# One transformer block: modulated norm, gated two-branch attention, convolutional gated feed-forward

A Trainium2 kernel in Tile, and a series of changes to it. Each change is traced through the code, then its result is given.

The kernel runs 256 tokens through a modulated norm, latent and windowed attention with output gates, an output projection, and a gated feed-forward with a short convolution. `Weights` streams an fp32 weight block through rotating `raw`, `whi` and `wlo` slots and splits it into a high and a low part, and `mm3` or `mm3t` issues three matmuls into a PSUM bank. Generators in `bg["gen"]` compute the modulation vectors in the background: `pump` advances only the first of them, while `need` and `drain` force completion. SBUF pools open and close by phase, with `hp`, `blk`, `atc` and `wp2` on the right side, and slot waits and data dependencies, tracked per tile, order the engines.

## The inputs

The reference program's inputs, by name, type and shape:

~~~text
x: float32 [1, 256, 2048]
c: float32 [1, 2048]
w_ada: float32 [1, 2048, 12288]
b_ada: float32 [1, 12288]
g_pre_mix: float32 [1, 2048]
g_post_mix: float32 [1, 2048]
w_in: float32 [1, 2048, 8000]
g_q_lat: float32 [1, 768]
w_uq: float32 [1, 768, 3072]
g_kv_lat: float32 [1, 512]
w_ukv: float32 [1, 512, 4096]
rel_bias: float32 [32, 32]
sinks: float32 [1, 32]
w_o: float32 [1, 2048, 2048]
g_pre_ffn: float32 [1, 2048]
g_post_ffn: float32 [1, 2048]
w_up: float32 [1, 2048, 11264]
conv_w: float32 [1, 3, 11264]
conv_b: float32 [1, 11264]
w_down: float32 [1, 5632, 2048]
~~~

## The kernel

This version passes the check below.

~~~python
import math
from contextlib import ExitStack
import numpy as np
import concourse.bass as bass
import concourse.tile as tile
from concourse import mybir
from concourse._compat import with_exitstack
F32 = mybir.dt.float32
F32R = mybir.dt.float32r
AF = mybir.ActivationFunctionType
ALU = mybir.AluOpType
P = 128
D = 2048
T = 256
KC = D // P
DFF = 5632
NF = DFF // P
EPS = 1e-6
NEG = -1e30
KGS = [2, 2, 4, 4, 4]
NEARLY = 8
WT = 1024
USTR = 384
NBLK = 24
@with_exitstack
def block_kernel(ctx: ExitStack, tc: tile.TileContext, a, out: bass.AP):
    nc = tc.nc
    pe, act, dve, pool = nc.tensor, nc.scalar, nc.vector, nc.gpsimd
    PS = bass.MemoryType.PSUM
    const = ctx.enter_context(tc.tile_pool(name="const", bufs=1))
    dram = ctx.enter_context(tc.tile_pool(name="dram", bufs=1, space=bass.MemoryType.DRAM))
    hp_ctx = ExitStack()
    hp = hp_ctx.enter_context(tc.tile_pool(name="hp", bufs=16, side="right"))
    w_ctx = ExitStack()
    W = {"pool": w_ctx.enter_context(tc.tile_pool(name="wp1", bufs=1)), "n": (5, 5, 5)}
    psp = ctx.enter_context(tc.tile_pool(name="psp", bufs=1, space=PS))
    PSN = {"mm": 3, "sc": 2, "tp": 2, "o": 1}
    def bank(tag):
        return psp.tile([P, 512], F32, tag=tag, bufs=PSN[tag], name="bk_" + tag)
    S = {}
    turn = {"i": 0}
    def bank2():
        turn["i"] += 1
        return bank("sc" if turn["i"] % 5 in (2, 4) else "mm")
    bg = {"gen": [], "rate": 0.0, "due": 0.0}
    def pump(n=None):
        if n is None:
            bg["due"] += bg["rate"]
        else:
            bg["due"] = n
        while bg["due"] >= 1.0 and bg["gen"]:
            bg["due"] -= 1.0
            if next(bg["gen"][0], "end") == "end":
                bg["gen"].pop(0)
    def drain():
        pump(1e9)
        bg["due"] = 0.0
    done = []
    def need(rows):
        while not any(r is rows for r in done):
            pump(1)
    def load_raw(src, w, W=W):
        raw = W["pool"].tile([P, WT], F32, tag="raw", bufs=W["n"][0], name="raw")
        W["last"] = nc.sync.dma_start(raw[:, :w], src)
        return raw
    def load_bg(src, w):
        if "bg" not in W:
            return load_raw(src, w)
        raw = W["bg"].tile([P, WT], F32, tag="raw2", bufs=4, name="raw2")
        W["last"] = nc.sync.dma_start(raw[:, :w], src)
        return raw
    class Weights:
        def __init__(self, src, w, step=WT, W=W):
            self.step = step
            self.parts = []
            for o in range(0, w, step):
                n = min(step, w - o)
                raw = load_raw(src[:, o:o + n], n, W)
                hi = W["pool"].tile([P, WT], F32R, tag="whi", bufs=W["n"][1], name="whi")
                lo = W["pool"].tile([P, WT], F32R, tag="wlo", bufs=W["n"][2], name="wlo")
                act.copy(hi[:, :n], raw[:, :n])
                W["i"] = W.get("i", 0) + 1
                eng = pool if W["i"] % W.get("nth", 10**9) == 0 else dve
                eng.tensor_tensor(lo[:, :n], raw[:, :n], hi[:, :n].bitcast(F32), op=ALU.subtract)
                self.parts.append((hi, lo))
                pump()
        def cut(self, o, width=P):
            hi, lo = self.parts[o // self.step]
            o %= self.step
            return hi[:, o:o + width], lo[:, o:o + width]
    def mm3(o, w, x, start, stop):
        (wh, wl), (xh, xl) = w, x
        pe.matmul(o, wh, xh, start=start, stop=False)
        pe.matmul(o, wh, xl, start=False, stop=False)
        pe.matmul(o, wl, xh, start=False, stop=stop)
    def mm3t(o, w, x, half, start, stop):
        (wh, wl), (xh, xl) = w, x
        ch, cl = xh[:, half * P:half * P + P], xl[:, half * P:half * P + P]
        pe.matmul(o, ch, wh, start=start, stop=False)
        pe.matmul(o, ch, wl, start=False, stop=False)
        pe.matmul(o, cl, wh, start=False, stop=stop)
    def split_pair(src, pl, tag, bufs):
        hi = pl.tile([P, 512], F32R, tag=tag, bufs=bufs, name=tag + "_hi")
        lo = pl.tile([P, 512], F32R, tag=tag, bufs=bufs, name=tag + "_lo")
        act.copy(hi, src)
        dve.tensor_tensor(lo, src, hi.bitcast(F32), op=ALU.subtract)
        return [(hi[:, j * T:j * T + T], lo[:, j * T:j * T + T]) for j in range(2)]
    blk_ctx = ExitStack()
    atc = blk_ctx.enter_context(tc.tile_pool(name="atc", bufs=1, side="right"))
    blkp = blk_ctx.enter_context(tc.tile_pool(name="blk", bufs=NBLK, side="right"))
    xp_ctx = ExitStack()
    xp = xp_ctx.enter_context(tc.tile_pool(name="xp", bufs=1))
    def const_load(name, shape, eng=None, pl=const):
        t = pl.tile(shape, F32, name="c_" + name)
        (eng or pool).dma_start(t, a[name])
        return t
    cT = const_load("cT", [P, KC], nc.sync)
    xT = xp.tile([P, KC, T], F32, name="xT")
    for i in range(4):
        nc.sync.dma_start(xT[:, 4 * i:4 * i + 4, :], a["xT"][:, 4 * i:4 * i + 4, :])
    ident = const_load("ident", [P, P])
    ones = const.tile([P, P], F32, name="ones")
    pool.memset(ones, 1.0)
    epst = const.tile([P, 1], F32, name="epst")
    pool.memset(epst, EPS)
    bada = const_load("b_adaT", [P, 6 * KC])
    gcol = const_load("gcol", [P, 2 * KC + 6 + 4])
    G_MIX, G_FFN, G_Q, G_KV = 0, KC, 2 * KC, 2 * KC + 6
    def ctile(name, shape):
        return atc.tile(shape, F32, name="c_" + name)
    perm = ctile("perm", [P, P])
    cosT = ctile("cosT", [P, T])
    sinT = ctile("sinT", [P, T])
    sink6 = ctile("sink6", [P, 16, 6])
    cmask = ctile("cmask", [P, T])
    relb = ctile("rel_bias", [32, 32])
    identh = atc.tile([P, P], F32, name="identh")
    pool.tensor_scalar(identh, ident, 0.5, None, op0=ALU.mult)
    csil = const.tile([P, KC], F32, name="csil")
    cth = const.tile([P, KC], F32, name="cth")
    act.activation(cth, cT, AF.Tanh, scale=0.5)
    dve.tensor_scalar(cth, cth, 0.5, 0.5, op0=ALU.mult, op1=ALU.add)
    dve.tensor_tensor(csil, cth, cT, op=ALU.mult)
    cpad = const.tile([P, KC, 32], F32, name="cpad")
    dve.memset(cpad, 0.0)
    dve.tensor_copy(cpad[:, :, 0:1], csil.rearrange("p (k o) -> p k o", o=1))
    ps_ss = bank("tp")
    for k in range(0, KC, 2):
        sq = xp.tile([P, 2, T], F32, tag="sq", bufs=2, name="sq")
        act.activation(sq, xT[:, k:k + 2, :], AF.Square)
        for i in range(2):
            pe.matmul(ps_ss[:, :T], ones, sq[:, i, :], start=(k + i == 0), stop=(k + i == KC - 1))
    rstd = xp.tile([P, T], F32, name="rstd")
    act.activation(rstd, ps_ss[:, :T], AF.Sqrt, scale=1.0 / D, bias=epst)
    dve.reciprocal(rstd, rstd)
    for k in range(KC):
        dve.tensor_tensor(xT[:, k, :], xT[:, k, :], rstd, op=ALU.mult)
    def ada_gen(src, width, rows, col, on_pe, share=10**9):
        nj = KC // src.shape[0]
        w = 4 * width
        n = src.shape[0]
        acc = None
        ps = bank(on_pe) if on_pe else None
        for t in range(n):
            raw = load_bg(src[t], nj * w)
            for i in range(nj):
                j = t * nj + i
                if on_pe and t % share != share - 1:
                    for g in range(4):
                        o = i * w + g * width
                        pe.matmul(ps[32 * g:32 * g + 32, :width], cpad[:, j, :], raw[:, o:o + width],
                                  start=(j == 0), stop=(j == KC - 1))
                    continue
                r = raw[:, i * w:i * w + w]
                if acc is None:
                    acc = const.tile([P, WT], F32, tag="acc", bufs=1, name="acc")
                    dve.tensor_scalar(acc[:, :w], r, csil[:, j:j + 1], None, op0=ALU.mult)
                else:
                    dve.scalar_tensor_tensor(acc[:, :w], r, csil[:, j:j + 1], acc[:, :w], op0=ALU.mult, op1=ALU.add)
            yield
        if acc is not None:
            ps = ps if on_pe else bank("tp")
            for g in range(4):
                pe.matmul(ps[32 * g:32 * g + 32, :width], ones[:, :32], acc[:, g * width:g * width + width],
                          start=not on_pe, stop=True)
        act.copy(rows[:, col:col + width], ps[:, :width])
    rows1 = const.tile([P, 512], F32, name="rows1")
    rows2 = const.tile([P, 512], F32, name="rows2")
    s1 = const.tile([P, KC], F32, name="s1")
    sh1 = const.tile([P, KC], F32, name="sh1")
    hs = [None] * KC
    def early_gen(kg, k0, s):
        w = s * 64
        rows = rows2
        yield from ada_gen(a["w_ada1"][kg], w, rows, 0, "sc", 2 if kg else 10**9)
        nb = w // P
        ps = bank("tp")
        for b in range(nb):
            pe.matmul(ps[:, 4 * b:4 * b + 4], rows[:, b * P:(b + 1) * P], ident[:, 0:P:32], start=True, stop=True)
        pv = ps[:, :4 * nb].rearrange("p (b g) -> p g b", g=4)
        bs = bada[:, KC + k0:KC + k0 + s].rearrange("p (g b) -> p g b", g=2)
        s1v = s1[:, k0:k0 + s].rearrange("p (g b) -> p g b", g=2)
        dve.scalar_tensor_tensor(s1v, pv[:, 0:2, :], 1.0, bs, op0=ALU.add, op1=ALU.add)
        dve.tensor_tensor(s1[:, k0:k0 + s], s1[:, k0:k0 + s], gcol[:, G_MIX + k0:G_MIX + k0 + s], op=ALU.mult)
        dve.tensor_tensor(sh1[:, k0:k0 + s].rearrange("p (g b) -> p g b", g=2), pv[:, 2:4, :],
                          bada[:, k0:k0 + s].rearrange("p (g b) -> p g b", g=2), op=ALU.add)
        for k in range(k0, k0 + s, 2):
            for kk in (k, k + 1):
                ht = xT[:, kk, :]
                dve.tensor_scalar(ht, ht, s1[:, kk:kk + 1], sh1[:, kk:kk + 1], op0=ALU.mult, op1=ALU.add)
            hs[k:k + 2] = split_pair(xT[:, k:k + 2, :].rearrange("p a b -> p (a b)"), hp, "h", 16)
    s2 = const.tile([P, KC], F32, name="s2")
    sh2 = const.tile([P, KC], F32, name="sh2")
    def gate_gen(which, rows):
        for half in range(2):
            yield from ada_gen(a["w_ada2"][which][half], T, rows, half * T, None)
        done.append(rows)
    def cols_gen(which, dst, bofs):
        rows = rows2
        yield from gate_gen(which, rows)
        ps = bank("tp")
        for b in range(4):
            pe.matmul(ps[:, 4 * b:4 * b + 4], rows[:, b * P:(b + 1) * P], ident[:, 0:P:32], start=True, stop=True)
        dve.tensor_tensor(dst.rearrange("p (g b) -> p g b", b=4), ps[:, 0:16].rearrange("p (b g) -> p g b", g=4),
                          bada[:, bofs:bofs + KC].rearrange("p (g b) -> p g b", b=4), op=ALU.add)
        if dst is s2:
            dve.tensor_scalar(s2, s2, 1.0, None, op0=ALU.add)
            dve.tensor_tensor(s2, s2, gcol[:, G_FFN:G_FFN + KC], op=ALU.mult)
    skew = [dram.tile([8, P, T], F32, name=f"skew{i}") for i in range(4)]
    def toeplitz():
        oh = blkp.tile([P, 512], F32, tag="blk", name="oh")[0:32, :USTR]
        negm = blkp.tile([P, 512], F32, tag="blk", name="negm")[0:32, :USTR]
        with tc.issue_after(W["last"].ins):
            for t, n in ((relb, "rel_bias"), (oh, "onehot"), (negm, "negm"), (perm, "perm"), (cosT, "cosT"),
                         (sinT, "sinT"), (sink6, "sink6"), (cmask, "cmask")):
                nc.sync.dma_start(t, a[n])
        psu = bank("tp")
        pe.matmul(psu[0:32, :USTR], relb, oh, start=True, stop=True)
        ud = blkp.tile([P, 512], F32, tag="blk", name="ud")[0:32, :USTR]
        dve.tensor_tensor(ud, negm, psu[0:32, :USTR], op=ALU.add)
        for kv in range(4):
            r = ud[8 * kv:8 * kv + 8, :]
            nc.sync.dma_start(skew[kv], bass.AP(tensor=r.tensor, offset=r.offset + 127, ap=[r.ap[0], [-1, P], [1, T]]))
    NPAIR = 8 + (NEARLY // 2) * 3
    pairs = [None] * NPAIR
    k0s = np.cumsum([0] + KGS[:-1]).tolist()
    def early_z(kg, hooks):
        s, k0 = KGS[kg], k0s[kg]
        nblk = 2048 // (s * P)
        order = []
        for i in range(NPAIR):
            order += [("kr", 6)] if i == 6 else [("vs", 7), ("vs2", 7)] if i == 7 else [(0, i), (1, i)]
        src = a["w_in1"][kg]
        b = None
        for off in range(0, len(order), nblk):
            n = min(nblk, len(order) - off)
            w = n * P * s
            wt = Weights(src[:, off * P * s:off * P * s + w], w, WT if n == nblk else n * P * (s // 2))
            for u in range(n):
                what, i = order[off + u]
                if what in (0, "kr", "vs"):
                    b = bank("mm")
                if what == "vs":
                    for half in range(2):
                        for kk in range(s):
                            mm3t(b[:, half * T:half * T + T], wt.cut(kk * n * P + u * P, 2 * P), hs[k0 + kk], half,
                                 kk == 0, kk == s - 1)
                elif what != "vs2":
                    c0 = T if what == 1 else 0
                    for kk in range(s):
                        mm3(b[:, c0:c0 + T], wt.cut(kk * n * P + u * P), hs[k0 + kk], kk == 0, kk == s - 1)
                if what in (1, "kr", "vs2"):
                    wd = T if i == 6 else 2 * T
                    if kg == 0:
                        pairs[i] = blkp.tile([P, 512], F32, tag="blk", name="pair")
                        act.copy(pairs[i][:, :wd], b[:, :wd])
                    else:
                        dve.tensor_tensor(pairs[i][:, :wd], pairs[i][:, :wd], b[:, :wd], op=ALU.add)
                    if i in hooks:
                        hooks[i]()
    W["bg"] = xp
    bg["gen"] = [early_gen(0, 0, KGS[0])]
    drain()
    for kg in range(len(KGS) - 1):
        bg["gen"] = [early_gen(kg + 1, k0s[kg + 1], KGS[kg + 1])]
        nz = (15 + 3 * NEARLY) * P * KGS[kg] / WT
        bg["rate"] = KC * 256 * KGS[kg + 1] / WT / nz * 1.4
        early_z(kg, {})
        drain()
    del W["bg"]
    xp_ctx.close()
    at_ctx = ExitStack()
    at = at_ctx.enter_context(tc.tile_pool(name="at", bufs=2, reuse_waits="tile"))
    def lat(first, n, width, gofs, tag):
        npair = n // 2
        ps = bank("tp")
        for i in range(npair):
            sq = at.tile([P, 512], F32, tag="tmp", name="sq2")
            act.activation(sq, pairs[first + i], AF.Square)
            for j in range(2):
                pe.matmul(ps[:, :T], ones, sq[:, j * T:j * T + T], start=(i + j == 0), stop=(i == npair - 1 and j == 1))
        r = at.tile([P, T], F32, tag="ropet", bufs=2, name="rl")
        act.activation(r, ps[:, :T], AF.Sqrt, scale=1.0 / width, bias=epst)
        dve.reciprocal(r, r)
        res = []
        for i in range(npair):
            pr = pairs[first + i]
            for j in range(2):
                v = pr[:, j * T:j * T + T]
                dve.scalar_tensor_tensor(v, v, gcol[:, gofs + 2 * i + j:gofs + 2 * i + j + 1], r, op0=ALU.mult, op1=ALU.mult)
            res += split_pair(pr, blkp, "blk", NBLK)
        return res
    def rope(src, dst):
        ps = bank("tp")
        pe.matmul(ps[:, :T], perm, src, start=True, stop=True)
        t = at.tile([P, T], F32, tag="ropet", bufs=2, name="ropet")
        dve.tensor_tensor(t, src, cosT, op=ALU.mult)
        t2 = at.tile([P, T], F32, tag="ropet", bufs=2, name="ropet2")
        dve.tensor_tensor(t2, ps[:, :T], sinT, op=ALU.mult)
        pool.tensor_tensor(dst, t, t2, op=ALU.add)
    cqn, ckn = [], []
    krp = atc.tile([P, 2, T], F32, name="krp")
    ksp = atc.tile([P, 4, 2, T], F32, name="ksp")
    def latents():
        krr = at.tile([P, T], F32, tag="ropeq", bufs=3, name="krr")
        rope(pairs[6][:, :T], krr)
        pool.memset(krp, 0.0)
        pool.tensor_copy(krp[0:64, 0, :], krr[0:64, :])
        pool.tensor_copy(krp[64:128, 1, :], krr[64:128, :])
        pool.memset(ksp, 0.0)
        for kv in range(4):
            src = pairs[5][(kv % 2) * 64:(kv % 2) * 64 + 64, (kv // 2) * T:(kv // 2) * T + T]
            act.mul(ksp[0:64, kv, 0, :], src, 0.125)
            act.mul(ksp[64:128, kv, 1, :], src, 0.125)
        cqn.extend(lat(0, 6, 768, G_Q, "cq"))
        ckn.extend(lat(3, 4, 512, G_KV, "ck"))
    MLA_SCALE = 192.0 ** -0.5
    mixs = [None] * 8
    mx2 = []
    zt = {}
    def late_z(n):
        b = bank("mm")
        for j in range(2):
            wt = Weights(a["w_in2"][2 * n + j], 2048)
            for k in range(KC):
                mm3(b[:, j * T:j * T + T], wt.cut(k * P), hs[k], k == 0, k == KC - 1)
        p = blkp.tile([P, 512], F32, tag="blk", name="pair")
        act.copy(p, b)
        zt.setdefault(NEARLY // 2 + n // 3, []).append(p)
    ropes = {}
    projs = {}
    def pair_proj(i):
        def two(src, xs, scale, tag):
            n = len(xs)
            wt = Weights(src, 2 * n * P, n * P)
            b = bank("mm")
            for j in range(2):
                for k in range(n):
                    mm3(b[:, j * T:j * T + T], wt.cut((j * n + k) * P), xs[k], k == 0, k == n - 1)
            r = at.tile([P, 512], F32, tag=tag, name=tag)
            if scale is None:
                act.copy(r, b)
            else:
                act.mul(r, b, scale)
            return r
        qn = two(a["w_uqn"][i], cqn, MLA_SCALE, "qn")
        if i % 2 == 0:
            qr0 = two(a["w_uqr"][i // 2], cqn, MLA_SCALE, "tmp")
            for j in range(2):
                ropes[i + j] = at.tile([P, T], F32, tag="ropeq", bufs=3, name="qr")
                rope(qr0[:, j * T:j * T + T], ropes[i + j])
        kn = two(a["w_ukv"][i][:, :1024], ckn, None, "kn")
        wt = Weights(a["w_ukv"][i][:, 1024:], 1024)
        b = bank("mm")
        for half in range(2):
            for k in range(4):
                mm3t(b[:, half * T:half * T + T], wt.cut(k * T, T), ckn[k], half, k == 0, k == 3)
        vt = at.tile([P, 512], F32, tag="vt", name="vt")
        act.copy(vt, b)
        projs[i] = (qn, ropes[i], kn, vt)
    def step(h):
        qn, qr, kn, vt = projs[h // 2]
        e = h % 2
        kv = h // 4
        zp = zt[h // 2]
        vst = pairs[7]
        bias = at.tile([P, 2, T], F32, tag="bias", name="bias")
        pool.dma_start(bias, skew[kv][2 * (h % 4):2 * (h % 4) + 2].rearrange("h p b -> p h b"))
        qs = zp[0][:, e * T:e * T + T]
        tg = zp[1 + e]
        act.activation(tg, tg, AF.Tanh, scale=0.5)
        sm = at.tile([P, 3, 384], F32, tag="sm", bufs=2, name="sm")
        mx = at.tile([P, 6], F32, tag="mx", name="mx")
        for i in range(3):
            sc = bank("sc")
            for c0, c1, q0, kw in ((0, P, 0, P), (P, 384, P, T)):
                if i == 0:
                    qsl = slice(e * T + q0, e * T + q0 + P)
                    pe.matmul(sc[:, c0:c1], qn[:, qsl], kn[:, e * T:e * T + kw], start=True, stop=False)
                    pe.matmul(sc[:, c0:c1], qr[:, q0:q0 + P], krp[:, e, :kw], start=False, stop=True)
                else:
                    pe.matmul(sc[:, c0:c1], qs[:, q0:q0 + P], ksp[:, kv, i - 1, :kw], start=True, stop=True)
            bt = cmask if i == 0 else bias[:, i - 1, :]
            for j, (c0, c1, b0) in enumerate(((0, P, P), (P, 384, 0))):
                col = 2 * i + j
                dve.tensor_tensor_reduce(sm[:, i, c0:c1], sc[:, c0:c1], bt[:, b0:T], 1.0, sink6[:, h, col:col + 1],
                                         op0=ALU.add, op1=ALU.max, accum_out=mx[:, col:col + 1])
        nm = at.tile([P, 6], F32, tag="nm", name="nm")
        dve.tensor_scalar(nm, mx, -1.0, None, op0=ALU.mult)
        es = at.tile([P, 6], F32, tag="es", name="es")
        dve.tensor_tensor(es, sink6[:, h, :], nm, op=ALU.add)
        act.activation(es, es, AF.Exp)
        den = at.tile([P, 6], F32, tag="den", name="den")
        for i in range(3):
            for j, (c0, c1) in enumerate(((0, P), (P, 384))):
                col = 2 * i + j
                act.activation(sm[:, i, c0:c1], sm[:, i, c0:c1], AF.Exp, bias=nm[:, col:col + 1],
                               accum_out=den[:, col:col + 1])
        dve.tensor_tensor(den, den, es, op=ALU.add)
        dve.reciprocal(den, den)
        dg = at.tile([P, 6, P], F32, tag="dg", bufs=1, name="dg")
        for col in range(6):
            if col in (2, 3):
                act.mul(dg[:, col, :], identh, den[:, col:col + 1])
            else:
                dve.tensor_scalar(dg[:, col, :], identh, den[:, col:col + 1], None, op0=ALU.mult)
        ob = bank("o")
        for i in range(3):
            tp = bank("tp")
            for c, col in ((0, 0), (1, 1), (2, 1)):
                pe.matmul(tp[:, c * P:c * P + P], sm[:, i, c * P:c * P + P], dg[:, 2 * i + col, :], start=True, stop=True)
            pT = at.tile([P, 384], F32, tag="pT", bufs=2, name="pT")
            act.copy(pT, tp[:, :384])
            if i == 0:
                o = ob[:, 0:T]
                vv = [vt[:, t * T + e * P:t * T + e * P + P] for t in range(2)]
            else:
                o = ob[64 * (i - 1):64 * i, T:2 * T]
                vv = [vst[:, t * T + kv * 64:t * T + kv * 64 + 64] for t in range(2)]
            pe.matmul(o, vv[0], pT[:, 0:T], start=True, stop=False)
            pe.matmul(o[:, P:T], vv[1], pT[:, T:384], start=False, stop=True)
        tm = at.tile([P, 512], F32, tag="tmp", name="tm")
        dve.scalar_tensor_tensor(tm, tg, 1.0, ob, op0=ALU.add, op1=ALU.mult)
        if e == 0:
            mixs[h // 2] = blkp.tile([P, 512], F32, tag="blk", name="mix")
        pool.tensor_tensor(mixs[h // 2][:, e * T:e * T + T], tm[:, 0:T], tm[:, T:512], op=ALU.add)
    warm = const.tile([P, 1], F32, name="warm")
    bg["gen"] = [gate_gen(0, rows1), cols_gen(2, s2, 4 * KC), cols_gen(1, sh2, 3 * KC)]
    bg["rate"] = 0.6
    early_z(len(KGS) - 1, {3: toeplitz, 8: latents, 14: lambda: pair_proj(0)})
    for i in range(NEARLY // 2):
        zt[i] = pairs[8 + 3 * i:11 + 3 * i]
    bg["rate"] = 0.8
    W["nth"] = 10**9
    late = list(range((16 - NEARLY) // 2 * 3))
    nlate = len(late)
    for i in range(8):
        if i < 7:
            pair_proj(i + 1)
        step(2 * i)
        step(2 * i + 1)
        while late and nlate - len(late) < (i + 1) * nlate / 6.5:
            late_z(late.pop(0))
        if not late:
            for m in range(len(mx2) // 2, i + 1):
                mx2.extend(split_pair(mixs[m], hp, "h", 16))
    need(rows1)
    act.activation(warm, mixs[7][:, :1], AF.Sqrt, scale=0.0, bias=epst)
    at_ctx.close()
    blk_ctx.close()
    w2_ctx = ExitStack()
    W2 = {"pool": w2_ctx.enter_context(tc.tile_pool(name="wp2", bufs=1, side="right", reuse_waits="tile")),
          "n": (4, 6, 6)}
    W["nth"] = 10**9
    wo_ctx = ExitStack()
    wo = wo_ctx.enter_context(tc.tile_pool(name="wo", bufs=1, reuse_waits="tile"))
    x1 = wo.tile([P, 2, D], F32, name="x1")
    yg = wo.tile([P, 2, D], F32, name="yg")
    for t in range(2):
        nc.sync.dma_start(x1[:, t, :], a["x"][t * P:(t + 1) * P, :])
    ssq = const.tile([P, 2, 4], F32, name="ssq")
    def down(src, nk, xs, rows, b_name, g_name, yt, ssq_t, pl, nlast, hook=None):
        for g in range(4):
            gs = slice(g * 512, g * 512 + 512)
            gate = pl.tile([P, 512], F32, tag="gt", bufs=2, name="gate")
            nc.sync.dma_start(gate, a[b_name][:, gs])
            gpost = pl.tile([P, 512], F32, tag="gt", bufs=2, name="gpost")
            nc.sync.dma_start(gpost, a[g_name][:, gs])
            bs = [bank2() for _ in range(2)]
            nkt = nk // 4
            for kt in range(nkt):
                if g < 3 or kt < nkt - nlast:
                    wt = Weights(src[g * nkt + kt], 2048)
                    for kk in range(4):
                        k = 4 * kt + kk
                        for t in range(2):
                            mm3t(bs[t], wt.cut(kk * 512, 512), xs[k], t, k == 0, k == nk - 1)
                elif kt == nkt - nlast:
                    wts = [Weights(src[g * nkt + q], 2048) for q in range(kt, nkt)]
                    if hook:
                        hook()
                    for t in range(2):
                        for k in range(4 * kt, nk):
                            mm3t(bs[t], wts[k // 4 - kt].cut(k % 4 * 512, 512), xs[k], t, k == 0, k == nk - 1)
                if kt == max(0, nkt - nlast - 1):
                    if g == 0:
                        need(rows)
                    sel = pl.tile([P, P], F32, tag="sel", bufs=1, name="sel")
                    pool.tensor_copy(sel, ident[:, 32 * g:32 * g + 1].broadcast_to([P, P]))
                    ps = bank("tp")
                    pe.matmul(ps, sel, rows, start=True, stop=True)
                    dve.tensor_tensor(gate, gate, ps, op=ALU.add)
                    pool.tensor_tensor(gate, gate, gpost, op=ALU.mult)
            for t in range(2):
                sqd = pl.tile([P, 512], F32, tag="sqd", bufs=1, name="sqd")
                act.activation(sqd, bs[t], AF.Square, accum_out=ssq_t[:, t, g:g + 1])
                dve.tensor_tensor(yt(t, g), bs[t], gate, op=ALU.mult)
    def row_rstd(dst, ssum):
        act.activation(dst, ssum, AF.Sqrt, scale=1.0 / D, bias=epst)
        dve.reciprocal(dst, dst)
    bg["rate"] = 0.6
    up0 = []
    down(a["w_o"], KC, mx2, rows1, "b_gt1", "g_post_mix", lambda t, g: yg[:, t, g * 512:g * 512 + 512], ssq, wo, 2,
         lambda: up0.extend(Weights(a["w_up"][q * NF], 2048, W=W2) for q in range(2)))
    drain()
    r1 = const.tile([P, 2], F32, name="r1")
    ss1 = const.tile([P, 2], F32, name="ss1")
    x1d = dram.tile([T, D], F32, name="x1d")
    ss2 = const.tile([P, 2, 4], F32, name="ss2")
    r2 = const.tile([P, 2], F32, name="r2")
    ss2s = const.tile([P, 2], F32, name="ss2s")
    dg2 = wo.tile([P, 2, P], F32, name="dg2")
    for t in range(2):
        dve.tensor_reduce(ss1[:, t:t + 1], ssq[:, t, :], axis=mybir.AxisListType.X, op=ALU.add)
        row_rstd(r1[:, t:t + 1], ss1[:, t:t + 1])
        for g in range(4):
            sl = slice(g * 512, g * 512 + 512)
            dve.scalar_tensor_tensor(x1[:, t, sl], yg[:, t, sl], r1[:, t:t + 1], x1[:, t, sl], op0=ALU.mult, op1=ALU.add)
            sqd = wo.tile([P, 512], F32, tag="sqd", bufs=1, name="sqd")
            act.activation(sqd, x1[:, t, sl], AF.Square, accum_out=ss2[:, t, g:g + 1])
        dve.tensor_reduce(ss2s[:, t:t + 1], ss2[:, t, :], axis=mybir.AxisListType.X, op=ALU.add)
        row_rstd(r2[:, t:t + 1], ss2s[:, t:t + 1])
        dve.tensor_scalar(dg2[:, t, :], ident, r2[:, t:t + 1], None, op0=ALU.mult)
    h2 = []
    for k in range(0, KC, 2):
        b = bank("mm")
        for j in range(2):
            for t in range(2):
                pe.matmul(b[:, j * T + t * P:j * T + t * P + P], x1[:, t, (k + j) * P:(k + j + 1) * P], dg2[:, t, :],
                          start=True, stop=True)
        ht = wo.tile([P, 512], F32, tag="gt", bufs=2, name="ht")
        act.activation(ht[:, :T], b[:, :T], AF.Identity, scale=s2[:, k:k + 1], bias=sh2[:, k:k + 1])
        dve.tensor_scalar(ht[:, T:], b[:, T:], s2[:, k + 1:k + 2], sh2[:, k + 1:k + 2], op0=ALU.mult, op1=ALU.add)
        h2.extend(split_pair(ht, hp, "h", 16))
    for t in range(2):
        nc.sync.dma_start(x1d[t * P:(t + 1) * P, :], x1[:, t, :])
    wo_ctx.close()
    w_ctx.close()
    W.update(W2)
    ff = ctx.enter_context(tc.tile_pool(name="ff", bufs=1, reuse_waits="tile"))
    gs = []
    up_ctx = ExitStack()
    up = up_ctx.enter_context(tc.tile_pool(name="up", bufs=2, reuse_waits="tile"))
    cw = up.tile([P, 4, 2 * NF], F32, name="cw", bufs=1)
    pool.dma_start(cw, a["convT"])
    bg["gen"] = [gate_gen(3, rows2)]
    bg["rate"] = 0.6
    for j in range(NF):
        e = j % 2
        if e == 0:
            us = [up.tile([P, 512], F32, tag=f"u{q}", name="u") for q in range(2)]
        bs = [bank2()[:, :T] for q in range(2)]
        if j == 0:
            wts = up0
            for k in range(KC):
                for q in range(2):
                    mm3(bs[q], wts[q].cut(k * P), h2[k], k == 0, k == KC - 1)
        for q in range(2):
            fblk = q * NF + j
            o = bs[q]
            if j:
                wt = Weights(a["w_up"][fblk], 2048)
                for k in range(KC):
                    mm3(o, wt.cut(k * P), h2[k], k == 0, k == KC - 1)
            u = us[q][:, e * T:e * T + T]
            act.activation(u, o, AF.Identity, scale=cw[:, 2, fblk:fblk + 1], bias=cw[:, 3, fblk:fblk + 1])
            dve.scalar_tensor_tensor(u[:, 1:], o[:, :T - 1], cw[:, 1, fblk:fblk + 1], u[:, 1:], op0=ALU.mult, op1=ALU.add)
            dve.scalar_tensor_tensor(u[:, 2:], o[:, :T - 2], cw[:, 0, fblk:fblk + 1], u[:, 2:], op0=ALU.mult, op1=ALU.add)
        if e == 1:
            sa = up.tile([P, 512], F32, tag="sa", bufs=1, name="sa")
            act.activation(sa, us[0], AF.Silu)
            if j == NF - 1:
                act.activation(warm, sa[:, :1], AF.Sqrt, scale=0.0, bias=epst)
            pool.tensor_tensor(sa, sa, us[1], op=ALU.mult)
            gs.extend(split_pair(sa, ff, "g", NF))
    drain()
    up_ctx.close()
    fin = ctx.enter_context(tc.tile_pool(name="fin", bufs=1, reuse_waits="tile"))
    x2 = [[hp.tile([P, 512], F32, tag="h", name="x2") for g in range(4)] for t in range(2)]
    y2 = [[hp.tile([P, 512], F32, tag="h", name="y2") for g in range(4)] for t in range(2)]
    for t in range(2):
        for g in range(4):
            nc.sync.dma_start(x2[t][g], x1d[t * P:(t + 1) * P, g * 512:g * 512 + 512])
    ssq2 = const.tile([P, 2, 4], F32, name="ssq2")
    down(a["w_down"], NF, gs, rows2, "b_gt2", "g_post_ffn", lambda t, g: y2[t][g], ssq2, fin, 3)
    r3 = const.tile([P, 2], F32, name="r3")
    ss3 = const.tile([P, 2], F32, name="ss3")
    for t in range(2):
        dve.tensor_reduce(ss3[:, t:t + 1], ssq2[:, t, :], axis=mybir.AxisListType.X, op=ALU.add)
        row_rstd(r3[:, t:t + 1], ss3[:, t:t + 1])
        for g in range(4):
            sl = slice(g * 512, g * 512 + 512)
            dve.scalar_tensor_tensor(y2[t][g], y2[t][g], r3[:, t:t + 1], x2[t][g], op0=ALU.mult, op1=ALU.add)
            nc.sync.dma_start(out[t * P:(t + 1) * P, sl], y2[t][g])
    w2_ctx.close()
    hp_ctx.close()
def _consts():
    pos = np.arange(T, dtype=np.float32)
    inv = (np.float32(10000.0) ** (-np.arange(0, 64, 2, dtype=np.float32) / np.float32(64))).astype(np.float32)
    ang = (pos[None, :] * inv[:, None]).astype(np.float32)
    cosT = np.tile(np.cos(ang), (4, 1)).astype(np.float32)
    sinT = np.tile(np.sin(ang), (4, 1)).astype(np.float32)
    perm = np.zeros((P, P), np.float32)
    for b in (0, 64):
        for i in range(32):
            perm[b + 32 + i, b + i] = -1.0
            perm[b + i, b + 32 + i] = 1.0
    q = np.arange(P)[:, None]
    k = np.arange(P)[None, :]
    cmask = np.concatenate([np.zeros((P, P)), np.where(k <= q, 0.0, NEG)], 1).astype(np.float32)
    n = np.arange(128)
    large = 16 + (np.log(np.maximum(n, 1).astype(np.float32) / np.float32(16)) / np.float32(math.log(8.0))
                  * np.float32(16)).astype(np.int32)
    bucket = np.where(n < 16, n, np.minimum(large, 31))
    onehot = np.zeros((32, USTR), np.float32)
    negm = np.full((32, USTR), NEG, np.float32)
    for d in range(128):
        onehot[bucket[d], 255 - d] = 1.0
        negm[:, 255 - d] = 0.0
    return dict(cosT=cosT, sinT=sinT, perm=perm, cmask=cmask, onehot=onehot, negm=negm,
                ident=np.eye(P, dtype=np.float32))
def _early_cols():
    r = np.arange
    cols = [r(0, 1280), r(3392, 3648), r(1280, 1344), r(1280, 1344), r(3648, 3904)]
    for i in range(NEARLY // 2):
        cols.append(_step_cols(i))
    return np.concatenate(cols)
def _step_cols(i):
    r = np.arange
    h0, h1 = 2 * i, 2 * i + 1
    return np.concatenate([r(1344 + P * h0, 1344 + P * h0 + 2 * P),
                           r(3904 + P * h0, 3904 + P * h0 + P), r(5952 + P * h0, 5952 + P * h0 + P),
                           r(3904 + P * h1, 3904 + P * h1 + P), r(5952 + P * h1, 5952 + P * h1 + P)])
def _blocks(w, cols):
    return w[:, cols].reshape(w.shape[0] // P, P, len(cols)).transpose(1, 0, 2)
def _layout(i):
    c_ = np.ascontiguousarray
    L = {}
    x = i["x"].reshape(T, D)
    L["x"] = c_(x)
    L["xT"] = c_(x.T.reshape(KC, P, T).transpose(1, 0, 2))
    L["cT"] = c_(i["c"].reshape(KC, P).T)
    wa = i["w_ada"].reshape(D, 6 * D)
    ba = i["b_ada"].reshape(6, D)
    L["b_adaT"] = c_(ba.reshape(6 * KC, P).T)
    k0 = 0
    w1, wi = [], []
    win = i["w_in"].reshape(D, 8000)
    early = _early_cols()
    for s in KGS:
        sc = wa[:, D + k0 * P:D + (k0 + s) * P]
        sh = wa[:, k0 * P:(k0 + s) * P]
        m = np.concatenate([sc, sh], 1)
        nj = WT // (s * 256)
        w1.append(m.reshape(KC // nj, nj, P, s * 256).transpose(0, 2, 1, 3).reshape(KC // nj, P, WT))
        m = win[k0 * P:(k0 + s) * P][:, early]
        nblk = 2048 // (s * P)
        parts = []
        for o in range(0, len(early), nblk * P):
            b = m[:, o:o + nblk * P]
            parts.append(b.reshape(s, P, b.shape[1]).transpose(1, 0, 2).reshape(P, -1))
        wi.append(np.concatenate(parts, 1))
        k0 += s
    for g in range(len(KGS)):
        L[f"w_ada1_{g}"] = c_(w1[g])
        L[f"w_in1_{g}"] = c_(wi[g])
    L["w_in2"] = c_(np.stack([_blocks(win, _step_cols(j)[b * P:(b + 1) * P]).reshape(P, 2048)
                              for j in range(NEARLY // 2, 8) for b in range(6)]))
    for n, j in enumerate((2, 3, 4, 5)):
        L[f"w_ada2_{n}"] = c_(wa[:, j * D:(j + 1) * D].reshape(KC, P, 4, 2, T).transpose(3, 0, 1, 2, 4).reshape(2, KC, P, WT))
    L["b_gt1"] = c_(np.broadcast_to(ba[2], (P, D)))
    L["b_gt2"] = c_(np.broadcast_to(ba[5], (P, D)))
    L["g_post_mix"] = c_(np.broadcast_to(i["g_post_mix"].reshape(D), (P, D)))
    L["g_post_ffn"] = c_(np.broadcast_to(i["g_post_ffn"].reshape(D), (P, D)))
    L["gcol"] = c_(np.concatenate([i[n].reshape(-1, P).T for n in
                                   ("g_pre_mix", "g_pre_ffn", "g_q_lat", "g_kv_lat")], 1))
    uq = i["w_uq"].reshape(768, 16, 192)
    qn = uq[:, :, :128].reshape(6, P, 8, 2, P).transpose(2, 1, 3, 0, 4)
    L["w_uqn"] = c_(qn.reshape(8, P, 1536))
    qr = uq[:, :, 128:].reshape(6, P, 4, 2, P).transpose(2, 1, 3, 0, 4)
    L["w_uqr"] = c_(qr.reshape(4, P, 1536))
    ukv = i["w_ukv"].reshape(4, P, 8, 2, 256)
    kn = ukv[..., :128].transpose(2, 1, 3, 0, 4).reshape(8, P, 1024)
    v = ukv[..., 128:].transpose(2, 1, 0, 3, 4).reshape(8, P, 1024)
    L["w_ukv"] = c_(np.concatenate([kn, v], 2))
    L["rel_bias"] = c_(i["rel_bias"])
    sk = i["sinks"].reshape(16, 2)
    s6 = np.full((16, 3, 2), NEG, np.float32)
    s6[:, 1:, :] = sk[:, :, None]
    L["sink6"] = c_(np.broadcast_to(s6.reshape(1, 16, 6), (P, 16, 6)))
    def rows(w, nk):
        return c_(w.reshape(nk // 4, 4, P, 4, 512).transpose(3, 0, 2, 1, 4).reshape(nk, P, 2048))
    L["w_o"] = rows(i["w_o"].reshape(D, D), KC)
    L["w_down"] = rows(i["w_down"].reshape(DFF, D), NF)
    L["w_up"] = c_(i["w_up"].reshape(KC, P, 2 * NF, P).transpose(2, 1, 0, 3).reshape(2 * NF, P, 2048))
    cv = np.concatenate([i["conv_w"].reshape(3, 2 * NF, P), i["conv_b"].reshape(1, 2 * NF, P)], 0)
    L["convT"] = c_(cv.transpose(2, 0, 1))
    L.update(_consts())
    return L
def kernel(**inputs):
    import concourse.bacc as bacc
    from concourse.bass_utils import run_bass_kernel_spmd
    L = _layout({k: np.asarray(v) for k, v in inputs.items()})
    nc = bacc.Bacc("TRN2", target_bir_lowering=False, num_devices=1)
    arrays, a = {}, {}
    for name, v in L.items():
        arrays[f"in_{name}_dram"] = v
        a[name] = nc.dram_tensor(f"in_{name}_dram", v.shape, mybir.dt.from_np(v.dtype), kind="ExternalInput").ap()
    for base, n in (("w_ada1", len(KGS)), ("w_in1", len(KGS)), ("w_ada2", 4)):
        a[base] = [a[f"{base}_{g}"] for g in range(n)]
    o = nc.dram_tensor("out_0_dram", (T, D), F32, kind="ExternalOutput").ap()
    with tile.TileContext(nc, schedule_with_timeline_sim=True) as tc:
        block_kernel(tc, a, o)
    r = run_bass_kernel_spmd(nc, [arrays], core_ids=[0])
    return r.results[0]["out_0_dram"].reshape(1, T, D)
~~~

## The check

Each version is built for the chip and then run in the instruction-level simulator with its race detector on. The run must end, and the outputs must be finite and agree with the reference within bounds. A version can fail by a data race (a PSUM bank conflict among them), a semaphore race, a deadlock, NaN or inf, wrong values, a read of memory that it has not written, or a refusal by the build. The simulator fills memory that was never written with NaN and refuses most reads of bytes that still belong to an earlier tile. Tile gives a tile its slot at its first write; tiles of one tag take their slots in the order in which the code first writes them, while other ready work may be reordered; a deadlock over slots is found when the kernel is built.

## Change 1, to the kernel above

~~~diff
--- before.py
+++ after.py
@@ -192,7 +192,7 @@
     def early_gen(kg, k0, s):
         w = s * 64
         rows = rows2
-        yield from ada_gen(a["w_ada1"][kg], w, rows, 0, "sc", 2 if kg else 10**9)
+        yield from ada_gen(a["w_ada1"][kg], w, rows, 0, "sc")
         nb = w // P
         ps = bank("tp")
         for b in range(nb):
@@ -211,13 +211,13 @@
             hs[k:k + 2] = split_pair(xT[:, k:k + 2, :].rearrange("p a b -> p (a b)"), hp, "h", 16)
     s2 = const.tile([P, KC], F32, name="s2")
     sh2 = const.tile([P, KC], F32, name="sh2")
-    def gate_gen(which, rows):
+    def gate_gen(which, rows, on_pe=None):
         for half in range(2):
-            yield from ada_gen(a["w_ada2"][which][half], T, rows, half * T, None)
+            yield from ada_gen(a["w_ada2"][which][half], T, rows, half * T, on_pe)
         done.append(rows)
-    def cols_gen(which, dst, bofs):
+    def cols_gen(which, dst, bofs, on_pe=None):
         rows = rows2
-        yield from gate_gen(which, rows)
+        yield from gate_gen(which, rows, on_pe)
         ps = bank("tp")
         for b in range(4):
             pe.matmul(ps[:, 4 * b:4 * b + 4], rows[:, b * P:(b + 1) * P], ident[:, 0:P:32], start=True, stop=True)
@@ -240,7 +240,7 @@
         dve.tensor_tensor(ud, negm, psu[0:32, :USTR], op=ALU.add)
         for kv in range(4):
             r = ud[8 * kv:8 * kv + 8, :]
-            nc.sync.dma_start(skew[kv], bass.AP(tensor=r.tensor, offset=r.offset + 127, ap=[r.ap[0], [-1, P], [1, T]]))
+            pool.dma_start(skew[kv], bass.AP(tensor=r.tensor, offset=r.offset + 127, ap=[r.ap[0], [-1, P], [1, T]]))
     NPAIR = 8 + (NEARLY // 2) * 3
     pairs = [None] * NPAIR
     k0s = np.cumsum([0] + KGS[:-1]).tolist()
@@ -284,8 +284,8 @@
     for kg in range(len(KGS) - 1):
         bg["gen"] = [early_gen(kg + 1, k0s[kg + 1], KGS[kg + 1])]
         nz = (15 + 3 * NEARLY) * P * KGS[kg] / WT
-        bg["rate"] = KC * 256 * KGS[kg + 1] / WT / nz * 1.4
-        early_z(kg, {})
+        bg["rate"] = KC * 256 * KGS[kg + 1] / WT / nz * 1.05
+        early_z(kg, {2: toeplitz} if kg == 3 else {})
         drain()
     del W["bg"]
     xp_ctx.close()
~~~

The change drops the `share` split from `early_gen`, adds unused `on_pe` parameters, slows the early pump, moves the `skew` store to the gpsimd queue, and adds a `toeplitz` hook at `kg == 3` alongside the existing one. Two things are to be checked: whether both `toeplitz` calls find `blk` slots beside the live `pairs`, and whether the rewritten `skew` and `atc` tables are complete before their readers.

`blkp` has 24 slots under tag `blk`, and `kg == 0` fills 20 with `pairs`. The first `toeplitz`, at `i == 2` of `kg == 3`, adds `oh`, `negm` and `ud`: 23. Their last reads are the `psu` matmul, the `ud` add and the four `skew` stores, none of which needs another `blk` tile, so the second call takes the spare slot and the returned ones. In `latents`, `rope` and the `ksp` copies finish with `pairs[6]` and `pairs[5]`, leaving 18. Five `split_pair` calls each add two and return one, peaking at 20, 21, 22, 23 and 24, which fits.

The second call reloads `relb` after the first `psu` matmul and rewrites the other tables and `skew` with equal values. `perm`, `cosT` and `sinT` are first read at hook 8, after hook 3; `sink6`, `cmask` and `skew` are read in `step`. The Trainium skill's DMA page says that one queue does not order two DMAs and the full completion count does; dependency tracking puts that wait before each `bias` load.

Verdict: it passes the check.

Result: the version passed the check.

## Change 2, to the kernel above

~~~diff
--- before.py
+++ after.py
@@ -155,34 +155,41 @@
     dve.reciprocal(rstd, rstd)
     for k in range(KC):
         dve.tensor_tensor(xT[:, k, :], xT[:, k, :], rstd, op=ALU.mult)
-    def ada_gen(src, width, rows, col, on_pe, share=10**9):
+    def ada_gen(src, width, rows, col, on_pe, eng="v"):
         nj = KC // src.shape[0]
         w = 4 * width
-        n = src.shape[0]
-        acc = None
-        ps = bank(on_pe) if on_pe else None
-        for t in range(n):
-            raw = load_bg(src[t], nj * w)
-            for i in range(nj):
-                j = t * nj + i
-                if on_pe and t % share != share - 1:
+        if on_pe:
+            ps = bank(on_pe)
+            for t in range(src.shape[0]):
+                raw = load_bg(src[t], nj * w)
+                for i in range(nj):
+                    j = t * nj + i
                     for g in range(4):
                         o = i * w + g * width
                         pe.matmul(ps[32 * g:32 * g + 32, :width], cpad[:, j, :], raw[:, o:o + width],
                                   start=(j == 0), stop=(j == KC - 1))
-                    continue
-                r = raw[:, i * w:i * w + w]
-                if acc is None:
-                    acc = const.tile([P, WT], F32, tag="acc", bufs=1, name="acc")
-                    dve.tensor_scalar(acc[:, :w], r, csil[:, j:j + 1], None, op0=ALU.mult)
-                else:
-                    dve.scalar_tensor_tensor(acc[:, :w], r, csil[:, j:j + 1], acc[:, :w], op0=ALU.mult, op1=ALU.add)
-            yield
-        if acc is not None:
-            ps = ps if on_pe else bank("tp")
+                yield
+        else:
+            acc = const.tile([P, WT], F32, tag="acc", bufs=1, name="acc")
+            for t in range(src.shape[0]):
+                raw = load_bg(src[t], nj * w)
+                for i in range(nj):
+                    j = t * nj + i
+                    r = raw[:, i * w:i * w + w]
+                    cj = csil[:, j:j + 1]
+                    if eng == "g":
+                        pool.tensor_scalar(acc[:, :w] if j == 0 else r, r, cj, None, op0=ALU.mult)
+                        if j:
+                            pool.tensor_tensor(acc[:, :w], acc[:, :w], r, op=ALU.add)
+                    elif j == 0:
+                        dve.tensor_scalar(acc[:, :w], r, cj, None, op0=ALU.mult)
+                    else:
+                        dve.scalar_tensor_tensor(acc[:, :w], r, cj, acc[:, :w], op0=ALU.mult, op1=ALU.add)
+                yield
+            ps = bank("tp")
             for g in range(4):
                 pe.matmul(ps[32 * g:32 * g + 32, :width], ones[:, :32], acc[:, g * width:g * width + width],
-                          start=not on_pe, stop=True)
+                          start=True, stop=True)
         act.copy(rows[:, col:col + width], ps[:, :width])
     rows1 = const.tile([P, 512], F32, name="rows1")
     rows2 = const.tile([P, 512], F32, name="rows2")
@@ -192,7 +199,7 @@
     def early_gen(kg, k0, s):
         w = s * 64
         rows = rows2
-        yield from ada_gen(a["w_ada1"][kg], w, rows, 0, "sc", 2 if kg else 10**9)
+        yield from ada_gen(a["w_ada1"][kg], w, rows, 0, "sc")
         nb = w // P
         ps = bank("tp")
         for b in range(nb):
@@ -211,13 +218,13 @@
             hs[k:k + 2] = split_pair(xT[:, k:k + 2, :].rearrange("p a b -> p (a b)"), hp, "h", 16)
     s2 = const.tile([P, KC], F32, name="s2")
     sh2 = const.tile([P, KC], F32, name="sh2")
-    def gate_gen(which, rows):
+    def gate_gen(which, rows, eng="v"):
         for half in range(2):
-            yield from ada_gen(a["w_ada2"][which][half], T, rows, half * T, None)
+            yield from ada_gen(a["w_ada2"][which][half], T, rows, half * T, None, eng)
         done.append(rows)
-    def cols_gen(which, dst, bofs):
+    def cols_gen(which, dst, bofs, eng="v"):
         rows = rows2
-        yield from gate_gen(which, rows)
+        yield from gate_gen(which, rows, eng)
         ps = bank("tp")
         for b in range(4):
             pe.matmul(ps[:, 4 * b:4 * b + 4], rows[:, b * P:(b + 1) * P], ident[:, 0:P:32], start=True, stop=True)
@@ -284,7 +291,7 @@
     for kg in range(len(KGS) - 1):
         bg["gen"] = [early_gen(kg + 1, k0s[kg + 1], KGS[kg + 1])]
         nz = (15 + 3 * NEARLY) * P * KGS[kg] / WT
-        bg["rate"] = KC * 256 * KGS[kg + 1] / WT / nz * 1.4
+        bg["rate"] = KC * 256 * KGS[kg + 1] / WT / nz * 1.05
         early_z(kg, {})
         drain()
     del W["bg"]
@@ -446,11 +453,11 @@
         pool.tensor_tensor(mixs[h // 2][:, e * T:e * T + T], tm[:, 0:T], tm[:, T:512], op=ALU.add)
     warm = const.tile([P, 1], F32, name="warm")
     bg["gen"] = [gate_gen(0, rows1), cols_gen(2, s2, 4 * KC), cols_gen(1, sh2, 3 * KC)]
-    bg["rate"] = 0.6
+    bg["rate"] = 0.4
     early_z(len(KGS) - 1, {3: toeplitz, 8: latents, 14: lambda: pair_proj(0)})
     for i in range(NEARLY // 2):
         zt[i] = pairs[8 + 3 * i:11 + 3 * i]
-    bg["rate"] = 0.8
+    bg["rate"] = 0.7
     W["nth"] = 10**9
     late = list(range((16 - NEARLY) // 2 * 3))
     nlate = len(late)
@@ -488,6 +495,8 @@
             nc.sync.dma_start(gpost, a[g_name][:, gs])
             bs = [bank2() for _ in range(2)]
             nkt = nk // 4
+            if g == 3 and hook:
+                hook()
             for kt in range(nkt):
                 if g < 3 or kt < nkt - nlast:
                     wt = Weights(src[g * nkt + kt], 2048)
@@ -497,8 +506,6 @@
                             mm3t(bs[t], wt.cut(kk * 512, 512), xs[k], t, k == 0, k == nk - 1)
                 elif kt == nkt - nlast:
                     wts = [Weights(src[g * nkt + q], 2048) for q in range(kt, nkt)]
-                    if hook:
-                        hook()
                     for t in range(2):
                         for k in range(4 * kt, nk):
                             mm3t(bs[t], wts[k // 4 - kt].cut(k % 4 * 512, 512), xs[k], t, k == 0, k == nk - 1)
@@ -564,7 +571,7 @@
     cw = up.tile([P, 4, 2 * NF], F32, name="cw", bufs=1)
     pool.dma_start(cw, a["convT"])
     bg["gen"] = [gate_gen(3, rows2)]
-    bg["rate"] = 0.6
+    bg["rate"] = 0.4
     for j in range(NF):
         e = j % 2
         if e == 0:
~~~

The change rewrites `ada_gen` without `share` and with an `eng` option, lowers four pump rates, and calls `hook` at the start of `g == 3` in `down`. Two things are to be checked: whether the `up0` tiles get `wp2` slots and keep them until `j == 0`, and whether `rows1`, `s2` and `sh2` are written before their readers at the lower rates.

`hook` is given only to the first `down` and fires once, at `g == 3`. It builds two `Weights` of 2048 columns with step 1024: four `raw`, four `whi` and four `wlo` tiles, against 4, 6 and 6 slots in `wp2`. Until `W.update(W2)` every other `Weights` draws on `wp1` and every `load_bg` on `wp1` or `xp`, so nothing competes. The `up0` tiles stay until the `j == 0` matmuls read them. At `j == 1` the first block takes `whi` tiles five and six; the seventh waits for matmuls already issued. The slots hold.

`rows1` is written by `gate_gen(0, rows1)`, first in `bg["gen"]`. `need(rows1)` calls `pump(1)` until that generator has appended `rows1` to `done`, before `down` reads it. `s2` and `sh2` come from the two `cols_gen` entries, and `drain()` after `down` empties the list before the `h2` loop. A lower rate moves steps to later `pump` calls and to those forced loops. `gate_gen(3, rows2)` is likewise drained before the second `down`. Every writer precedes its reader.

Verdict: it passes the check.

Result: the version passed the check.

## Change 3, on top of change 2

~~~diff
--- before.py
+++ after.py
@@ -453,11 +453,11 @@
         pool.tensor_tensor(mixs[h // 2][:, e * T:e * T + T], tm[:, 0:T], tm[:, T:512], op=ALU.add)
     warm = const.tile([P, 1], F32, name="warm")
     bg["gen"] = [gate_gen(0, rows1), cols_gen(2, s2, 4 * KC), cols_gen(1, sh2, 3 * KC)]
-    bg["rate"] = 0.4
+    bg["rate"] = 0.6
     early_z(len(KGS) - 1, {3: toeplitz, 8: latents, 14: lambda: pair_proj(0)})
     for i in range(NEARLY // 2):
         zt[i] = pairs[8 + 3 * i:11 + 3 * i]
-    bg["rate"] = 0.7
+    bg["rate"] = 0.8
     W["nth"] = 10**9
     late = list(range((16 - NEARLY) // 2 * 3))
     nlate = len(late)
@@ -495,8 +495,6 @@
             nc.sync.dma_start(gpost, a[g_name][:, gs])
             bs = [bank2() for _ in range(2)]
             nkt = nk // 4
-            if g == 3 and hook:
-                hook()
             for kt in range(nkt):
                 if g < 3 or kt < nkt - nlast:
                     wt = Weights(src[g * nkt + kt], 2048)
@@ -506,6 +504,8 @@
                             mm3t(bs[t], wt.cut(kk * 512, 512), xs[k], t, k == 0, k == nk - 1)
                 elif kt == nkt - nlast:
                     wts = [Weights(src[g * nkt + q], 2048) for q in range(kt, nkt)]
+                    if hook:
+                        hook()
                     for t in range(2):
                         for k in range(4 * kt, nk):
                             mm3t(bs[t], wts[k // 4 - kt].cut(k % 4 * 512, 512), xs[k], t, k == 0, k == nk - 1)
@@ -571,7 +571,7 @@
     cw = up.tile([P, 4, 2 * NF], F32, name="cw", bufs=1)
     pool.dma_start(cw, a["convT"])
     bg["gen"] = [gate_gen(3, rows2)]
-    bg["rate"] = 0.4
+    bg["rate"] = 0.6
     for j in range(NF):
         e = j % 2
         if e == 0:
~~~

The change raises three pump rates to 0.6, 0.8 and 0.6 and moves the `hook` call in `down` to just after `wts` is built. Two things are to be checked: whether `wts` and `up0` can hold their slots in `wp1` and `wp2` together, and whether `acc` and `rows2` pass between successive generators only after their last reads.

With `nk` 16 and `nlast` 2, `nkt` is 4 and `wts` holds two `Weights` of two parts each: four `raw`, `whi` and `wlo` tiles of the five each in `wp1`. The parts of `kt == 1` go back after matmuls issued earlier. `hook` then takes four `raw`, `whi` and `wlo` of the 4, 6 and 6 in `wp2`. The two sets come from different pools; a `pump()` inside `hook` takes only `raw` slots from `wp1`, where older `raw` tiles return after their split or their `acc` step. No tile of either set waits for the other.

`pump` steps only `bg["gen"][0]`, so generators follow one another. Each `acc` shares one slot in `const`; its last readers are the four matmuls against `ones[:, :32]`, and the next first write waits for them. `rows2` is one tile: `cols_gen(2, s2, 4 * KC)` reads it in four matmuls before `cols_gen(1, sh2, 3 * KC)` rewrites it, a tracked order. `gate_gen(3, rows2)` starts after the `drain()` that follows the first `down`, and the `drain()` before `up_ctx.close()` ends it before the last `down` reads `rows2`.

Verdict: it passes the check.

Result: the version passed the check.

## Change 4, on top of change 2

~~~diff
--- before.py
+++ after.py
@@ -170,7 +170,7 @@
                                   start=(j == 0), stop=(j == KC - 1))
                 yield
         else:
-            acc = const.tile([P, WT], F32, tag="acc", bufs=1, name="acc")
+            acc = (at if eng == "g" else W["pool"]).tile([P, WT], F32, tag="acc" + eng, bufs=1, name="acc" + eng)
             for t in range(src.shape[0]):
                 raw = load_bg(src[t], nj * w)
                 for i in range(nj):
~~~

The change allocates the `ada_gen` accumulator from `W["pool"]`, or from `at` when `eng` is `"g"`, under a tag carrying the engine letter, instead of from `const`. Two things are to be checked: whether SBUF has room for an `accv` tile in `wp1` and in `wp2` while `wo` is open, and whether each `accv` is last used before its pool closes.

No caller passes `"g"`, so `accv` comes from `W["pool"]` as it stands when each half starts. `gate_gen(0, rows1)` and the two `cols_gen` take it from `wp1`, `gate_gen(3, rows2)` from `wp2`. Each is a 4 KiB slot, and `const` loses its one `acc`. While `wo` is open, `wp1` is 15 × 4 + 4 = 64 KiB and `wp2`, which stays open to the end and so carries its own `accv`, is 16 × 4 + 4 = 68. `hp` is 32. `wo` is 16 + 16 for `x1` and `yg`, 4 for `gt`, 2 for `sqd`, 1 for `dg2` and 0.5 for `sel`: 39.5. That is 203.5. `rows1`, `rows2`, `cpad`, `ident`, `ones` and `bada` alone add 7.375 in `const`, making 210.875. The Trainium skill's SBUF page leaves about 208 KiB, so `wo` cannot be placed.

On lifetime, `drain()` after `down` ends the `wp1` users before `w_ctx.close()`, and another ends `gate_gen(3, rows2)` before `w2_ctx.close()`. That place is in order; the space for `wo` is what is missing.

Verdict: the build refuses it.

Result: the version was refused by the build.

~~~text
ValueError: Not enough space for pool "wo" with 39.5 kb per partition, max_allocated=0 in MemoryType.SB. There was 35.5 kb per partition left
  Pool allocated at kernel.py:483
  line 740, in kernel: block_kernel(tc, a, o)
~~~
